# A change to a kernel

A Trainium2 kernel in raw Bass. Each change is traced through the code before it is run; then its result is given, and at the end why.

## The inputs

From the reference program:

~~~python
D_MODEL = 1024
BATCH = 1
SEQ = 256
DEPTH = 2
GRID_W = 64
CTX_LEN = 256
MLA_HEADS = 8
MLA_NOPE = 64
MLA_ROPE = 32
MLA_V = 64
MLA_Q_LORA = 256
MLA_KV_LORA = 128
MLA_SCALE = (MLA_NOPE + MLA_ROPE) ** -0.5
NA_HEADS = 4
NA_HEAD_DIM = 64
NA_WIN_R = 8
NA_WIN_C = 16
NA_COL_BLOCK = 16
NA_KEY_COLS = 32
NA_SCALE = NA_HEAD_DIM ** -0.5
FT_GROUPS = 4
FT_GROUP_DIM = 64
N_EXPERTS = 16
N_GROUPS = 4
EXPERTS_PER_GROUP = N_EXPERTS // N_GROUPS
TOP_K = 2
EXPERT_FF = 256
ROPE_THETA = 10000.0
NORM_EPS = 1e-6
Q_BLOCK = 128
NEG_INF = -1e30
N_BRANCH = 3
MLA_WIDTH = MLA_HEADS * MLA_V
NA_WIDTH = NA_HEADS * NA_HEAD_DIM
FT_WIDTH = FT_GROUPS * FT_GROUP_DIM
IN_SPLITS = (MLA_Q_LORA, MLA_KV_LORA, MLA_ROPE, NA_WIDTH, NA_WIDTH, NA_WIDTH, FT_WIDTH)
IN_WIDTH = sum(IN_SPLITS)
kernel_name = 'hybrid_mla_natten_fnet_groupmoe_block'
_drawn_inputs = setup_inputs
def setup_inputs(seed: int = 0) -> dict:
    key = jax.random.key(seed)
    ks = jax.random.split(key, 32)
    cnt = [0]
    def nrm(shape, scale):
        k = ks[cnt[0]]
        cnt[0] += 1
        return jax.random.normal(k, shape, jnp.float32) * scale
    D = D_MODEL
    L = DEPTH
    return {
        'x': nrm((BATCH, SEQ, D), 1.0),
        'c': nrm((BATCH, D), 1.0),
        'ctx': nrm((BATCH, CTX_LEN, D), 1.0),
        'c_ctx': nrm((D,), 1.0),
        'w_ada': nrm((L, D, 6 * D), 0.5 * D ** -0.5),
        'b_ada': nrm((L, 6 * D), 0.02),
        'norm1_g': 1.0 + nrm((L, D), 0.05),
        'norm2_g': 1.0 + nrm((L, D), 0.05),
        'w_in': nrm((L, D, IN_WIDTH), D ** -0.5),
        'q_norm_g': 1.0 + nrm((L, MLA_Q_LORA), 0.05),
        'w_q_up': nrm((L, MLA_Q_LORA, MLA_HEADS * (MLA_NOPE + MLA_ROPE)), MLA_Q_LORA ** -0.5),
        'kv_norm_g': 1.0 + nrm((L, MLA_KV_LORA), 0.05),
        'w_kv_up': nrm((L, MLA_KV_LORA, MLA_HEADS * (MLA_NOPE + MLA_V)), MLA_KV_LORA ** -0.5),
        'na_rpb': nrm((L, NA_HEADS, 2 * NA_WIN_R - 1, 2 * NA_WIN_C - 1), 0.1),
        'w_gate': nrm((L, D, N_BRANCH * D), D ** -0.5),
        'b_gate': nrm((L, N_BRANCH * D), 0.02),
        'w_br_mla': nrm((L, MLA_WIDTH, D), MLA_WIDTH ** -0.5),
        'w_br_na': nrm((L, NA_WIDTH, D), NA_WIDTH ** -0.5),
        'w_br_ft': nrm((L, FT_WIDTH, D), FT_WIDTH ** -0.5),
        'w_out': nrm((L, D, D), D ** -0.5),
        'router_w': nrm((D, N_EXPERTS), D ** -0.5),
        'router_bias': nrm((N_EXPERTS,), 0.01),
        'w_e_gate': nrm((L, N_EXPERTS, D, EXPERT_FF), D ** -0.5),
        'w_e_up': nrm((L, N_EXPERTS, D, EXPERT_FF), D ** -0.5),
        'w_e_down': nrm((L, N_EXPERTS, EXPERT_FF, D), EXPERT_FF ** -0.5),
        'final_norm_g': 1.0 + nrm((D,), 0.05),
    }
def setup_inputs(seed=0):
    import zlib
    import numpy as np
    out = dict(_drawn_inputs(seed))
    spreads = {}
    factors = {'q_norm_g': 6.754, 'kv_norm_g': 8.0, 'na_rpb': 8.0, 'b_gate': 5.925}
    for name, (base, spread) in spreads.items():
        noise = np.random.default_rng([zlib.crc32(name.encode()), seed]).standard_normal(out[name].shape)
        drawn = base * np.exp(spread * noise) if base else spread * noise
        out[name] = jnp.asarray(drawn.astype(out[name].dtype))
    for name, factor in factors.items():
        out[name] = (out[name] * factor).astype(out[name].dtype)
    return out
~~~

## The kernel

This version passes the check below. Parts that the changes do not touch are left out, as marked.

~~~python
from contextlib import ExitStack
import concourse.bass as bass
from concourse import mybir
import numpy as np
F32 = mybir.dt.float32
F32R = mybir.dt.float32r
ALU = mybir.AluOpType
ACT = mybir.ActivationFunctionType
AX = mybir.AxisListType.X
P = 128
D = 1024
KB = D // P
S_LAT = 256
S_CTX = 256
T = S_LAT + S_CTX
# ... lines 16 to 22 left out
N_EXP, N_GRP = 16, 4
PER_GRP = N_EXP // N_GRP
# ... lines 25 to 31 left out
CW = 256
# ... lines 33 to 35 left out
N_MERGE = D // CW
N_OUT = D // CW
# ... lines 38 to 41 left out
N_MIX = N_IN + N_UP + 4 * N_MERGE + N_OUT
V_BADA, V_N1, V_N2, V_BG, V_QG, V_KVG = 0, 48, 56, 64, 88, 90
V_LAYER = 91
V_C = DEPTH * V_LAYER
# ... lines 46 to 52 stand in the diff
        base = nc.sbuf_base + (-nc.sbuf_base) % 64
        at = [base]
        def place(name, shape, dt, off=None):
            size = 4 * int(np.prod(shape[1:]))
            o = at[0] if off is None else off
            if off is None:
                at[0] += size + (-size) % 32
            return nc.alloc_sbuf_tensor_at(name, shape, dt, offset=o)
# ... lines 61 to 64 left out
        xc = nc.alloc_sbuf_tensor_at("xc", [P, KB, T], F32, offset=h_at)
        xtok = nc.alloc_sbuf_tensor_at("xtok", [P, T // P, D], F32, offset=h_at + 4 * KB * T)
# ... lines 67 to 71 left out
        sq = place("sq", [P, 2, T], F32)
        rinv = place("rinv", [P, T], F32)
        vec = place("vec", [P, V_ALL], F32)
        ident = place("ident", [P, P], F32)
# ... lines 76 to 82 stand in the diff
        junk = place("junk", [P, 8], F32)
        of_stream = nc.alloc_sbuf_tensor_at("of_stream", [P, 8], F32R, offset=at[0] - 32)
        smx = place("smx", [P, 2, 8], F32)
        lower_of = place("lower_of", [P, 4, 4], F32)
        before = place("before", [P, P], F32)
# ... lines 88 to 91 left out
        A0 = at[0]
        K1 = 1024
# ... lines 94 to 111 left out
        fpq = [place("fpq", [P, 512], F32, A0 + 89 * K1), rinv]
# ... lines 113 to 119 left out
        htok_hi = place("htok_hi", [P, 4, D], F32R, A0)
        htok_lo = place("htok_lo", [P, 4, D], F32R, A0 + 16 * K1)
        y_hi = place("y_hi", [P, 4, D], F32R, A0)
        y_lo = place("y_lo", [P, 4, D], F32R, A0 + 16 * K1)
        yx_hi = nc.alloc_sbuf_tensor_at("yx_hi", [P, 3, D], F32R, offset=h_at)
        yx_lo = nc.alloc_sbuf_tensor_at("yx_lo", [P, 3, D], F32R, offset=h_at + 16 * K1)
# ... lines 126 to 129 left out
        rt = place("rt", [P, 14, 4, N_EXP], F32, R0)
        shw = place("shw", [P, 2, KB, N_EXP], F32, R0)
        pairs6 = place("pairs6", [P, 4, 4, 8], F32, R0 + 2 * 256)
# ... lines 133 to 147 stand in the diff
        gsl = place("gsl", [P, 7, 4], F32, S0 + 192)
        over = place("over", [P, 4, 3], F32, S0 + 320)
        ahead = place("ahead", [P, 4], F32, S0 + 384)
# ... lines 151 to 159 left out
        bank = [ctx.enter_context(nc.psum_tensor(f"bank{i}", [P, 512], F32)) for i in range(8)]
        def sem(name):
            return ctx.enter_context(nc.semaphore(name))
        full = [sem(f"bank_full{i}") for i in range(8)]
        free = [sem(f"bank_free{i}") for i in range(8)]
# ... lines 165 to 177 left out
        xc_done = sem("xc_done")
        z_done = sem("z_done")
        stream_done = sem("stream_done")
# ... lines 181 to 186 stand in the diff
        gxhi_done = sem("gxhi_done")
        spread_done = sem("spread_done")
        spread_used = sem("spread_used")
# ... lines 190 to 196 left out
        sum_done = sem("sum_done")
# ... lines 198 to 215 left out
        mlo_done = sem("mlo_done")
# ... lines 217 to 230 left out
        pick_done = sem("pick_done")
# ... lines 232 to 237 left out
        def results(n, banks=None, chunk=False):
            got = []
            for i in range(n):
                b = banks[i] if banks else turn[0] % 8
                if not banks:
                    turn[0] += 1
                got.append((b, held[b]))
                if chunk:
                    of_chunk[b].append(held[b])
                held[b] += 1
            return got
        def nth(b, was):
            return was + 1 - sum(n < was for n in of_chunk[b])
# ... lines 251 to 266 left out
        for l in range(DEPTH):
# ... lines 268 to 270 left out
            s["naq"] = results(2, chunk=True)
            s["qss"], s["kvss"] = results(1), results(1)
            s["nak"], s["navu"] = results(2, chunk=True), results(4, chunk=True)
            s["qup"], s["kup"], s["vup"], s["ftp"], s["fto"] = [], [], [], [], []
            for g in range(4):
                s["qup"] += results(1) + results(1, chunk=(g == 3))
                if g < n_ft:
                    s["ftp"] += results(1)
                if 1 <= g <= n_ft:
                    s["fto"] += results(1)
            s["kup"] += results(2)
            if n_ft == 4:
                s["fto"] += results(1)
            s["kup"] += results(1) + results(1, chunk=True)
            s["vup"] += results(3) + results(1, chunk=True)
            its = items(l)
            s["S"] = [results(2, [2 * (i % 2), 2 * (i % 2) + 1]) for i in range(len(its))]
            s["PT"] = [results(nk // 2, [4, 5]) for _, _, _, _, nk in its]
            s["O"] = [results(1, [6])[0] for i in range(len(its) // 2)]
# ... lines 290 to 294 left out
            for j in range(N_MERGE):
                gate, lead = results(6, chunk=True), results(2, chunk=True)
                c0, c1 = results(1, chunk=True) + results(1), results(2, chunk=True)
# ... lines 298 to 304 stand in the diff
            n_ext = nq // P - 1
            n_it = 4 * (4 + n_ext)
            s["n_ext"], s["n_it"] = n_ext, n_it
            s["warm"] = results(1, [1], chunk=True)
            s["rank"] = results(1, [0])
            s["ind"] = results(2, [0, 1]) if l == 0 else []
            s["gs"] = [results(1, [2 + kb % 6])[0] for kb in range(KB)]
            s["gsl"], s["row"] = results(1, [5]), results(1, [6])
            s["gu"] = [results(1, [i % 2], chunk=True)[0] for i in range(n_it)]
            s["hdT"] = [results(1, [2 + i % 2])[0] for i in range(n_it)]
            s["Y"] = [results(2, [4, 5], chunk=True) for u in range(4 + n_ext)]
            s["gx"] = [results(1, [6 + i % 2])[0] for i in range(KB)]
            s["back"] = [results(1, [6 + i % 2])[0] for i in range(KB - 2)]
            s["back"] += [results(1, [i % 2])[0] for i in range(2)]
            s["back"] += [results(1, [6 + i % 2])[0] for i in range(KB - 2)]
            plan.append(s)
        last_norm = results(2, chunk=True)
# ... lines 322 to 332 left out
        first = {}
# ... lines 334 to 405 left out
        def _(sp):
            sp.dma_start(vec[:], vecs).then_inc(vec_in, 16)
# ... lines 408 to 436 left out
        def _(pool):
            nc.gpsimd.memset(ident[:], 0.0).then_inc(consts, 1)
            nc.gpsimd.memset(ones[:], 1.0).then_inc(consts, 1)
# ... lines 440 to 442 left out
            nc.gpsimd.affine_select(out=ident[:], in_=ident[:], compare_op=ALU.not_equal, fill=1.0, base=0,
                                    pattern=[[-1, P]], channel_multiplier=1).then_inc(consts, 1)
            pool.wait_ge(consts, 4)
            nc.gpsimd.affine_select(out=before[:], in_=ones[:], compare_op=ALU.is_gt, fill=0.0, base=0,
# ... lines 447 to 451 left out
            nc.gpsimd.affine_select(out=lower_of[:], in_=ones[:, 0:16].rearrange("p (i j) -> p i j", j=4), compare_op=ALU.is_gt,
# ... lines 453 to 460 left out
            for l in range(DEPTH):
# ... lines 462 to 467 left out
                pool.dma_start(fd[:], dft[:, 1024:1280].rearrange("p (a n) -> p a n", a=2)).then_inc(cst_in[l], 16)
                pool.dma_start(nab[:], biases[l]).then_inc(nab_in[l], 16)
# ... lines 470 to 475 stand in the diff
        @block.scalar
        def _(act):
            n_sq = [0]
            n_norm = [0]
            def half_high(g):
# ... lines 481 to 485 left out
                nc.scalar.copy(w_hi[:, g % N_HI, :], raw[:, ring_slot[c], o:o + HALF]).then_inc(hi_done, 1)
# ... lines 487 to 491 left out
            def square(src):
# ... lines 493 to 495 left out
                nc.scalar.activation(sq[:, n % 2, 0:src.shape[-1]], src, ACT.Square).then_inc(sq_done, 1)
                n_sq[0] += 1
            def root(res, n, width):
                b, was = res
                act.wait_ge(full[b], nth(b, was))
                ins = nc.scalar.activation(rinv[:, 0:n], bank[b][:, 0:n], ACT.Sqrt, bias=eps[:, 0:1], scale=1.0 / width)
# ... lines 502 to 505 left out
            def norm_root(res, nt):
                act.wait_ge(sum_done, n_norm[0])
                nc.scalar.activation(rs[:, 0:nt // P], bank[res[0][0]][:, 0:nt // P], ACT.Sqrt, bias=eps[:, 0:1],
                                     scale=1.0 / D).then_inc(free[res[0][0]], 1)
            def block_square(kb, nt):
                if kb >= 2:
                    act.wait_ge(acc_done, acc_from(n_norm[0]) + max(kb - 2, 1))
                nc.scalar.activation(sq[:, kb % 2, 0:nt], x[:, kb, 0:nt], ACT.Square).then_inc(nsq_done, 1)
# ... lines 514 to 519 left out
            def mod_rows(g):
# ... lines 521 to 523 left out
                nc.scalar.copy(group_rows(g), bank[group_bank(g)][:]).then_inc(ada_rows, 1)
# ... lines 525 to 542 left out
            def token_block(l, kb, nt):
                b, was = plan[l]["tok"][kb]
                act.wait_ge(full[b], nth(b, was))
# ... lines 546 to 549 left out
            nc.scalar.activation(cs[:, 8:8 + KB * N_COND].rearrange("p (k n) -> p k n", n=N_COND)[:, :, 0:2],
                                 vec[:, V_C:V_C + 2 * KB].rearrange("p (k s) -> p k s", s=2), ACT.Silu).then_inc(cs_done, 1)
# ... lines 552 to 559 left out
            for l in range(DEPTH):
# ... lines 561 to 569 left out
                for i, (b, was) in enumerate(L["qlat"]):
                    nc.scalar.copy(lat[:, i, 0:nq], bank[b][:, 0:nq]).then_inc(lat_done, 1)
                    square(bank[b][:, 0:nq])
                    act.wait_ge(sq_done, n_sq[0])
                    act.sem_inc(free[b], 1)
                b, was = L["kvlat"][0]
                nc.scalar.copy(lat[:, 2, :], bank[b][:]).then_inc(lat_done, 1)
# ... lines 577 to 579 left out
                act.sem_inc(free[b], 1)
# ... lines 581 to 589 left out
                def lat_high(i):
                    n = nq if i < 2 else T
                    act.wait_ge(latn_done, 3 * l + i + 1)
                    nc.scalar.copy(lat_hi[:, i, 0:n], lat[:, i, 0:n]).then_inc(lathi_done, 1)
# ... lines 594 to 599 left out
                for i, (b, was) in enumerate(L["nak"]):
                    nc.scalar.copy(nak[:, i, :], bank[b][:]).then_inc(free[b], 1)
                high(s0 + 6)
                chunk_done(s0 + 5)
                for i in range(0, nq // P, 2):
                    b, was = L["navu"][i]
                    nc.scalar.copy(u[:, i, :], bank[b][:, CW:2 * CW]).then_inc(ua_done, 1)
                high(s0 + 7)
                for i in (0, 2):
                    b, was = L["navu"][i]
                    nc.scalar.copy(nav[:, i, :], bank[b][:, 0:CW]).then_inc(free[b], 1)
                def spectrum(g):
                    b, was = L["ftp"][g]
                    act.wait_ge(full[b], nth(b, was))
                    nc.scalar.copy(fpq[g % 2][:], bank[b][:]).then_inc(free[b], 1)
                def fourier_high(g):
                    b, was = L["fto"][g]
                    act.wait_ge(full[b], nth(b, was))
                    t0 = (g // 2) * S_LAT
                    nc.scalar.copy(o_sp[:, 6 + g % 2, 0, t0:t0 + S_LAT], bank[b][:, 0:S_LAT]).then_inc(ohi_done, 1)
                def keys(i):
                    b, was = L["kup"][i]
                    act.wait_ge(full[b], nth(b, was))
                    nc.scalar.copy(k[0:64, 2 * i, :], bank[b][0:64, :])
                    nc.scalar.copy(k[0:64, 2 * i + 1, :], bank[b][64:128, :]).then_inc(free[b], 1)
# ... lines 625 to 634 left out
                for i in (0, 2):
                    b, was = L["vup"][i]
                    act.wait_ge(full[b], nth(b, was))
                    nc.scalar.copy(v[:, i, :], bank[b][:]).then_inc(free[b], 1)
# ... lines 639 to 649 left out
                def turned(i):
                    for half, (b, was) in enumerate(L["PT"][i]):
                        act.wait_ge(full[b], nth(b, was))
                        nc.scalar.copy(probT[:, i % 2, 2 * half:2 * half + 2, :], bank[b][:].rearrange("p (k q) -> p k q", k=2))\
                          .then_inc(free[b], 1)
                def out_high(i):
                    kind, h, q0, k0, nk = its[i]
                    b, was = L["O"][i // 2]
                    act.wait_ge(full[b], nth(b, was))
                    ob = h // 2 + (0 if kind == "mla" else 4)
                    nc.scalar.copy(o_sp[:, ob, 0, q0:q0 + S_LAT], bank[b][:, 0:S_LAT]).then_inc(ohi_done, 1)
# ... lines 661 to 680 left out
                for j in range(N_MERGE):
                    M = L["merge"][j]
                    for a in range(3):
# ... lines 684 to 686 left out
                        for c in range(2):
                            b, was = M["gate"][2 * a + c]
                            if j > 0:
                                act.wait_ge(mlo_done, 2 * (N_MERGE * l + j))
                            col = lay + V_BG + 8 * a + 2 * j + c
                            nc.scalar.activation(g3[:, a, c, 0:nq], bank[b][:, 0:nq], ACT.Sigmoid,
                                                 bias=vec[:, col:col + 1]).then_inc(free[b], 1)
                    for c in range(2):
                        half_high(2 * s + 4 + c)
                        act.wait_ge(m_done, 2 * (N_MERGE * l + j) + c + 1)
                        nc.scalar.copy(m_hi[:, 2 * j + c, 0:nq], g3[:, 0, c, 0:nq]).then_inc(mhi_done, 1)
# ... lines 698 to 700 left out
                for j in range(N_OUT):
                    if j > 0:
                        block_squares(L["out"][j - 1], (2 * j - 2, 2 * j - 1), nq)
                    half_high(2 * s + 4)
                    if j > 0:
                        token_block(l, 2 * j - 2, nt)
# ... lines 707 to 718 stand in the diff
                preload(ACT.Sigmoid)
                act.wait_ge(z_done, l + 1)
                nc.scalar.activation(rt[:, 0, 0:nt, :], rt[:, 1, 0:nt, :], ACT.Sigmoid).then_inc(sc_done, 1)
# ... lines 722 to 729 left out
                half_high(2 * s + 5)
                n_it, n_ext = L["n_it"], L["n_ext"]
# ... lines 732 to 738 stand in the diff
                    return nc.scalar.activation(to[:, kb, 0:n], bank[b][:, 0:n], ACT.Identity, bias=mod[:, l, 24 + kb, 0:1])
                if ns == 2:
                    slot_rows(0, 0, 512)
                for kb in range(KB):
                    b, was = L["gs"][kb]
                    act.wait_ge(full[b], nth(b, was))
# ... lines 745 to 750 left out
                def extra_high(kb):
                    b, was = L["gx"][kb]
                    act.wait_ge(full[b], nth(b, was))
# ... lines 754 to 758 left out
                def hidden_high(i):
                    b, was = L["hdT"][i]
                    act.wait_ge(full[b], nth(b, was))
                    nc.scalar.copy(hdT_hi[:, i % 2, :], bank[b][:, 0:FF]).then_inc(hdhi_done, 1)
                def rows_high(u):
                    chunk_done(down_chunk(l, 4 * u + 3))
                    to = y_hi[:, u, :] if u < 4 else yx_hi[:, u - 4, :]
                    for c in range(2):
                        b, was = L["Y"][u][c]
                        nc.scalar.copy(to[:, c * 512:(c + 1) * 512], bank[b][:]).then_inc(yhi_done, 1)
                for i in range(n_it + 1):
# ... lines 770 to 791 left out
                    if i == 0:
                        b, was = L["row"][0]
                        act.wait_ge(full[b], nth(b, was))
                        nc.scalar.copy(sbr[:, 0:nq], bank[b][:, 0:nq]).then_inc(free[b], 1)
# ... lines 796 to 802 left out
        def _(dve):
            n_link = [0]
            def link(ins):
                n_link[0] += 1
                ins.then_inc(chain, 1)
                dve.wait_ge(chain, n_link[0])
# ... lines 809 to 819 left out
            def gather_square(n, kb, nt):
# ... lines 821 to 823 left out
                nc.vector.tensor_tensor(rinv[:, 0:nt], sq[:, 0, 0:nt] if kb == 1 else rinv[:, 0:nt], sq[:, kb % 2, 0:nt],
                                        ALU.add).then_inc(acc_done, 1)
# ... lines 826 to 834 left out
            def norm(l, nt):
# ... lines 836 to 883 left out
                dve.sem_inc(free[b], 1)
            def modulated(g):
                dve.wait_ge(ada_turned, g + 1)
                b = group_bank(g)
                if g < n_early:
                    for a, (l, c) in enumerate(pairs[g]):
                        o = l * V_LAYER + V_BADA + 2 * c
                        ins = nc.vector.tensor_tensor(mod[:, l, 2 * c:2 * c + 2, :],
                                                      bank[b][:, 4 * a:4 * a + 4].rearrange("p (m s) -> p m s", s=2),
                                                      vec[:, o:o + 2].rearrange("p (m o) -> p m o", o=1)
                                                      .to_broadcast([P, 2, 2]), ALU.add)
                else:
# ... lines 896 to 898 left out
                    for r in range(n):
                        ins = nc.vector.tensor_tensor(
                            mod[:, l, 2 * c + 4 * r:2 * c + 4 * r + 4, :],
                            bank[b][:, 0:8 * n].rearrange("p (a w) -> p a w", w=2 * n)[:, :, 2 * r:2 * r + 2],
                            vec[:, o + 4 * r:o + 4 * r + 4].rearrange("p (a o) -> p a o", o=1).to_broadcast([P, 4, 2]), ALU.add)
                ins.then_inc(ada_mod, 1)
            def coefficients(l, which, k0, k1):
                o = l * V_LAYER + V_N1 + 8 * which
                dve.wait_ge(ada_mod, k1 // 2 if (l, which) == (0, 0) else ada_upto[0 if which == 0 else l])
                link(nc.vector.scalar_tensor_tensor(
                    out=coef[:, l, which, k0:k1, :], in0=mod[:, l, 24 * which + 8 + k0:24 * which + 8 + k1, :], scalar=1.0,
# ... lines 910 to 918 stand in the diff
                gather_square(0, kb, T)
            norm(0, T)
            for l in range(DEPTH):
                nq = T if l == 0 else S_LAT
                L = plan[l]
                s0 = first["in", l]
# ... lines 925 to 932 left out
                link(nc.vector.tensor_tensor(tmp[0:64, 1, :], bank[b][64:128, :], rp[64:128, 1, :], ALU.mult))
                dve.sem_inc(free[b], 1)
                nc.vector.tensor_tensor(k[64:128, 0, :], tmp[0:64, 0, :], tmp[0:64, 1, :], ALU.add)\
# ... lines 936 to 939 left out
                link(nc.vector.reciprocal(rinv[:, 0:nq], rinv[:, 0:nq]))
                dve.wait_ge(lat_done, 3 * l + 3)
                for i in range(2):
                    nc.vector.scalar_tensor_tensor(out=lat[:, i, 0:nq], in0=lat[:, i, 0:nq],
                                                   scalar=vec[:, lay + V_QG + i:lay + V_QG + i + 1],
                                                   in1=rinv[:, 0:nq], op0=ALU.mult, op1=ALU.mult)\
# ... lines 946 to 955 left out
                nc.vector.scalar_tensor_tensor(out=lat[:, 2, :], in0=lat[:, 2, :],
                                               scalar=vec[:, lay + V_KVG:lay + V_KVG + 1],
                                               in1=rinv[:], op0=ALU.mult, op1=ALU.mult).then_inc(latn_done, 1)
# ... lines 959 to 972 left out
                def query(h):
                    b, was = L["qup"][h]
                    if h < HEADS - 1:
                        dve.wait_ge(full[b], nth(b, was))
# ... lines 977 to 987 left out
                def keys(i):
                    b, was = L["kup"][i]
                    if i == 1:
                        dve.wait_ge(full[b], nth(b, was))
# ... lines 992 to 1005 left out
                dve.wait_ge(full[b], nth(b, was))
# ... lines 1007 to 1013 left out
                def maxima(i):
# ... lines 1015 to 1018 left out
                    for qb in range(2):
                        b, was = L["S"][i][qb]
                        dve.wait_ge(full[b], nth(b, was))
# ... lines 1022 to 1067 left out
                for j in range(N_MERGE):
# ... lines 1069 to 1085 left out
                    def merged_low(c):
                        dve.wait_ge(mhi_done, 2 * (N_MERGE * l + j) + c + 1)
                        nc.vector.tensor_tensor(m_lo[:, 2 * j + c, 0:nq], g3[:, 0, c, 0:nq],
                                                m_hi[:, 2 * j + c, 0:nq].bitcast(F32), ALU.subtract)\
                          .then_inc(mlo_done, 1)
# ... lines 1091 to 1095 left out
                    dve.wait_ge(full[b], nth(b, was))
# ... lines 1097 to 1116 left out
                nc.vector.tensor_reduce(shift[:], shw[:].rearrange("p s k e -> p s e k"), AX, ALU.add).then_inc(shw_done, 1)
                n_norm = 2 * l + 1
                for j in range(N_OUT):
# ... lines 1120 to 1125 left out
                    for c in range(2):
                        b, was = L["out"][j][c]
                        if c == 0:
                            dve.wait_ge(full[b], nth(b, was))
                        else:
                            chunk_done(s)
                        for st in range(ns):
                            t = slice(st * S_LAT, (st + 1) * S_LAT)
                            ins = nc.vector.scalar_tensor_tensor(
                                out=x[:, 2 * j + c, t], in0=bank[b][:, t], scalar=mod[:, l, 16 + 2 * j + c, st:st + 1],
                                in1=x[:, 2 * j + c, t], op0=ALU.mult, op1=ALU.add)
                        ins.then_inc(free[b], 1)
                        dve.wait_ge(free[b], was + 1)
                        for st in range(ns):
                            t = slice(st * S_LAT, (st + 1) * S_LAT)
                            ins = nc.vector.tensor_scalar(xc[:, 2 * j + c, t], x[:, 2 * j + c, t],
                                                          coef[:, l, 1, 2 * j + c, st:st + 1], None, ALU.mult)
                        ins.then_inc(xc_done, 1)
                    if j == 1:
                        b, was = L["shift"]
                        dve.wait_ge(full[b], nth(b, was))
                        nc.vector.tensor_copy(shift[:], bank[b][:, 0:2 * N_EXP].rearrange("p (s e) -> p s e", e=N_EXP))\
                          .then_inc(free[b], 1)
                    s += 1
                dve.sem_inc(x_done, 1)
                n_it, n_ext = L["n_it"], L["n_ext"]
                def R(i):
                    return rt[:, i, 0:nt, :]
# ... lines 1154 to 1159 left out
                def tt(o, a, b_, op):
                    link(nc.vector.tensor_tensor(o, a, b_, op))
                def total(o, i):
# ... lines 1163 to 1170 stand in the diff
                nc.vector.tensor_tensor(by_stream, by_stream, shift[:, 0:ns, :].rearrange("p s (o e) -> p s o e", o=1)
                                        .to_broadcast([P, ns, nt // ns, N_EXP]), ALU.add).then_inc(z_done, 1)
                dve.wait_ge(sc_done, l + 1)
                tt(R(1), R(0), over_t(vec[:, V_RB:V_RB + N_EXP]), ALU.add)
                sel, pr = G(R(1)), pairs6[:, 0:nt]
                nc.vector.tensor_tensor(pr[:, :, :, 0:3], sel[:, :, :, 0:3], sel[:, :, :, 1:4], ALU.add)
                nc.vector.tensor_tensor(pr[:, :, :, 3:5], sel[:, :, :, 0:2], sel[:, :, :, 2:4], ALU.add)
                tt(pr[:, :, :, 5:6], sel[:, :, :, 0:1], sel[:, :, :, 3:4], ALU.add)
                link(nc.vector.tensor_reduce(H(6, 0, 4), pr[:, :, :, 0:6], AX, ALU.max))
                def beaten(o, v):
# ... lines 1181 to 1183 left out
                    tt(wins[:, 0:nt, :, 4:8], vj, vi, ALU.is_equal)
                    tt(wins[:, 0:nt, :, 4:8], wins[:, 0:nt, :, 4:8],
# ... lines 1186 to 1193 left out
                link(nc.vector.memset(cum[:, 0:4], 0.0))
                for t in range(nt):
                    ins = nc.vector.tensor_tensor(cum[:, 4 * t + 4:4 * t + 8], cum[:, 4 * t:4 * t + 4], gm[:, t, :], ALU.add)
# ... lines 1197 to 1204 left out
                dve.wait_ge(full[b], nth(b, was))
# ... lines 1206 to 1217 left out
                nc.vector.tensor_tensor(H(12, 0, 4), H(12, 0, 4), rank, ALU.add).then_inc(free[b], 1)
                dve.wait_ge(free[b], was + 1)
                tt(H(12, 0, 4), H(12, 0, 4), gm, ALU.mult)
                nc.vector.tensor_reduce(slot[:, 0:nt], H(12, 0, 4), AX, ALU.add).then_inc(slot_done, 1)
# ... lines 1222 to 1276 left out
                def unit_gates():
                    b, was = L["gsl"][0]
                    dve.wait_ge(full[b], nth(b, was))
# ... lines 1280 to 1312 left out
                def onto_x(m, b, was):
                    dve.wait_ge(full[b], nth(b, was))
# ... lines 1315 to 1359 left out
                dve.sem_inc(x_done, 1)
                dve.sem_inc(moe_end, 1)
# ... lines 1362 to 1369 left out
        def _(pe):
            n_sq = [0]
            def claim(res):
                b, was = res
                if was:
                    pe.wait_ge(free[b], was)
# ... lines 1376 to 1379 left out
            def sums(res, n_blocks, nt):
# ... lines 1381 to 1389 left out
                pe.sem_inc(full[b], 1)
            def norm_sum(res, n, nt):
# ... lines 1392 to 1402 left out
                ins.then_inc(sum_done, 1)
# ... lines 1404 to 1462 left out
            pe.wait_ge(pick_done, 1)
# ... lines 1464 to 1471 left out
            for l in range(DEPTH):
# ... lines 1473 to 1655 left out
                for j in range(N_MERGE):
# ... lines 1657 to 1662 left out
                    for half in range(2):
                        pe.wait_ge(lo_done, 2 * s + half + 1)
                        for c in range(2):
                            for a, (k0, k1) in (((0, (0, 4)),), ((1, (4, 6)), (2, (6, 8))))[half]:
                                b, was = M["br"][c][a]
                                claim((b, was))
# ... lines 1669 to 1676 left out
                nt, n_it, n_ext = nq // P, L["n_it"], L["n_ext"]
                n_unit, ns = 4 + n_ext, nq // S_LAT
                bs, wass = L["norm2"][0]
# ... lines 1680 to 1696 stand in the diff
                    claim((b, was))
                    pe.wait_ge(sh2_done, l + 1)
                    for kb in range(4):
                        ins = nc.tensor.matmul(bank[b][0:4, kb * P:(kb + 1) * P], sh2[:, 4 * a + kb, :].bitcast(F32), ident[:],
                                               start=True, stop=True)
                    ins.then_inc(full[b], 1)
                for j in range(N_OUT):
                    for res in L["out"][j]:
                        claim(res)
                    for a in range(2):
                        pe.wait_ge(lo_done, 2 * s + a + 1)
                        for c, (b, was) in enumerate(L["out"][j]):
                            for kb in range(4 * a, 4 * a + 4):
                                pe.wait_ge(mlo_done, 8 * l + kb + 1)
# ... lines 1711 to 1716 left out
                        if a == 0 and j == 1:
                            b, was = L["shift"]
                            claim((b, was))
                            pe.wait_ge(shw_done, l + 1)
                            nc.tensor.matmul(bank[b][:, 0:2 * N_EXP], ones[:], shift[:].rearrange("p s e -> p (s e)"),
                                             start=True, stop=True).then_inc(full[b], 1)
# ... lines 1723 to 1743 stand in the diff
                def filler(n):
                    for _ in range(n):
                        nc.tensor.matmul(bank[bw][:, 0:256], ident[:], xc[:, 0, 0:256], start=True, stop=True)
# ... lines 1747 to 1752 left out
                claim((b, was))
                pe.wait_ge(tables, 1)
                pe.wait_ge(cum_done, l + 1)
                nc.tensor.matmul(bank[b][:, 0:4 * nt + 4], ones[:],
                                 rt[:, 13, 0:4, :].rearrange("p t e -> p (t e)")[:, 0:4 * nt + 4], start=True, stop=True)
                nc.tensor.matmul(bank[b][:, 0:4 * nt], before[:], rt[:, 7, 0:nt, 0:4], start=False, stop=True,
                                 skip_group_check=True).then_inc(full[b], 1)
# ... lines 1760 to 1762 left out
                pe.sem_inc(free[bw], 1)
                t0 = 0 if l == 0 else 4
                def slot_rows(a, c0, c1):
                    b, was = L["ind"][a]
                    claim((b, was))
# ... lines 1768 to 1771 left out
                    for t in range(nt):
                        o = 2 + t // 2
                        ins = nc.tensor.matmul(bank[b][0:4, 0:c1 - c0], of_stream[:, o:o + 4], perm[:, t, c0:c1],
                                               start=(t == 0), stop=(t == nt - 1))
                    ins.then_inc(full[b], 1)
                def gather(res, h, kb, c0, c1, start):
                    b, was = res
                    for t in range(nt):
                        pe.wait_ge(htok_done if h is htok_hi else htlo_done, t0 + t + 1)
                        if start and c0 == 0:
                            pe.wait_ge(perm_done, t0 + t + 1)
                        last = ns == 1 and not start and t == nt - 1
                        ins = nc.tensor.matmul(bank[b][:, 0:c1 - c0], h[:, t, kb * P:(kb + 1) * P], perm[:, t, c0:c1],
# ... lines 1785 to 1787 left out
                def shifted(res, kb, c0, c1):
                    if ns == 1:
                        return
                    b, was = res
                    bi, wasi = L["ind"][c0 // 512]
                    pe.wait_ge(free[bi], wasi + 1)
                    for bh, wash in L["sh4"]:
                        pe.wait_ge(free[bh], wash + 1)
                    nc.tensor.matmul(bank[b][:, 0:c1 - c0], sh4[:, kb * P:(kb + 1) * P], in_slot[:, c0:c1],
                                     start=False, stop=True).then_inc(full[b], 1)
                def gathered_high(kb):
                    claim(L["gs"][kb])
                    gather(L["gs"][kb], htok_hi, kb, 0, 512, True)
                def gathered_low(kb):
                    gather(L["gs"][kb], htok_lo, kb, 0, 512, False)
# ... lines 1803 to 1814 left out
                def up(i, a):
# ... lines 1816 to 1818 left out
                    if a == 0:
                        claim((b, was))
# ... lines 1821 to 1937 left out
def _chunks(i):
    got = [_over_width(i["w_ada"][l]) for l in range(DEPTH)]
    for l in range(DEPTH):
# ... lines 1941 to 1947 left out
        got.append(_over_rows(w[:, n1:n2]))
        qu = i["w_q_up"][l].reshape(2, P, HEADS, NOPE + ROPE)
        qu = np.concatenate([qu, qu[..., NOPE:][..., swap]], 3).reshape(2, P, -1)
        got.append(qu.transpose(1, 0, 2).reshape(1, P, CH))
        kv = i["w_kv_up"][l].reshape(KV_LORA, HEADS, NOPE + VD)
        rest = np.zeros((P, HALF - HEADS * NOPE), np.float32)
        kv = np.concatenate([kv[..., :NOPE].reshape(P, -1), rest, kv[..., NOPE:].reshape(P, -1), rest], 1)
        got.append(kv.reshape(1, P, CH))
        gate = _over_width(i["w_gate"][l]).reshape(3, N_MERGE, P, CH)
        br = _over_width(np.concatenate([i["w_br_mla"][l], i["w_br_na"][l], i["w_br_ft"][l]], 0))
        for j in range(N_MERGE):
            got += [gate[:, j], br[j:j + 1]]
        got.append(_over_width(i["w_out"][l]))
        for e in range(N_EXP):
            up = np.concatenate([i["w_e_gate"][l, e], i["w_e_up"][l, e]], 1)
            got.append(up.reshape(2, 4, P, 2 * FF).transpose(0, 2, 1, 3).reshape(2, P, CH))
            got.append(i["w_e_down"][l, e].reshape(2, P, D).transpose(1, 0, 2).reshape(1, P, CH))
# ... lines 1965 to 1967 left out
def _vectors(i):
    cols = []
    for l in range(DEPTH):
        cols += [_columns(i[n][l]) for n in ("b_ada", "norm1_g", "norm2_g", "b_gate", "q_norm_g", "kv_norm_g")]
    cols.append(np.stack([_columns(i["c"][0]), _columns(i["c_ctx"])], 2).reshape(P, 2 * KB))
    cols.append(_columns(i["final_norm_g"]))
# ... lines 1974 to 1979 stand in the diff
    inv = 10000.0 ** (-np.arange(n, dtype=np.float32) / n)
    t = np.arange(S_LAT)
    ang = np.concatenate([(t // GRID_W)[:, None] * inv, (t % GRID_W)[:, None] * inv], 1).astype(np.float32).T
    cos = np.concatenate([np.concatenate([np.cos(ang)] * 2, 0), np.ones((ROPE, S_CTX))], 1)
    sin = np.concatenate([np.concatenate([-np.sin(ang), np.sin(ang)], 0), np.zeros((ROPE, S_CTX))], 1)
    by_head = np.concatenate([np.ones((NOPE, T)), cos, sin], 0) * MLA_SCALE
    return np.stack([by_head, np.concatenate([cos, cos, sin, sin], 0)], 1).astype(np.float32)
def _dft_tables():
# ... lines 1988 to 1995 left out
    return np.concatenate([tok] + feat, 1).astype(np.float32)
# ... lines 1997 to 2006 left out
    full = np.where(seen, rpb[:, :, dr, dc], np.float32(NEG))
# ... lines 2008 to 2027 left out
~~~

## The check

Each version is built for the chip and then run in the instruction-level simulator with its race detector on. The run must end, and the outputs must be finite and agree with the reference within bounds. A version can fail by a data race, a semaphore race, a deadlock, NaN or inf, wrong values, a read of memory that it has not written, or a refusal by the build. The simulator fills memory that was never written with NaN and refuses most reads of bytes that still belong to an earlier tile.

## Change 1, to the kernel above

~~~diff
--- before.py
+++ after.py
@@ -46,7 +46,7 @@
 V_FN = V_C + 2 * KB
 V_RB = V_FN + KB
 V_RW = V_RB + N_EXP + 2
-V_ALL = V_RW + KB * N_EXP
+V_ALL = V_RW + KB * N_EXP + 16
 def build(nc, wts, xin, vecs, rope, dft, biases, out):
     ctx = ExitStack()
     with ctx:
@@ -76,7 +76,7 @@
         ones = place("ones", [P, P], F32)
         eps = place("eps", [P, 8], F32)
         cs = place("cs", [P, 8 + KB * N_COND], F32)
-        pick = place("pick", [P, 8], F32)
+        pick = place("pick", [P, N_EXP], F32)
         mod = place("mod", [P, DEPTH, MOD, 2], F32)
         coef = place("coef", [P, DEPTH, 2, KB, 2], F32)
         rs = place("rs", [P, T // P], F32)
@@ -133,15 +133,16 @@
         wins = place("wins", [P, 4, 4, 8], F32, R0 + 4 * 256)
         shift = place("shift", [P, 2, N_EXP], F32, R0 + 14 * 256)
         sh2 = place("sh2", [P, KB, 4], F32R, R0 + 15 * 256)
-        sh4 = place("sh4", [4, D], F32R, A0 + 74 * K1)
+        sh4 = place("sh4", [P, D], F32R, A0 + 74 * K1)
         sbr = place("sbr", [P, T], F32, A0 + 78 * K1)
         s_act = place("s_act", [P, 2, FF], F32, A0 + 80 * K1)
+        lrow = place("lrow", [P, T], F32, A0 + 80 * K1)
         hid = place("hid", [P, 2, FF], F32, A0 + 82 * K1)
         diag = place("diag", [P, 4, P], F32, A0 + 82 * K1)
         hdT_hi = place("hdT_hi", [P, 2, FF], F32R, A0 + 84 * K1)
         hdT_lo = place("hdT_lo", [P, 2, FF], F32R, A0 + 86 * K1)
         slots = place("slots", [P, 7 * P], F32, A0 + 88 * K1)
-        in_slot = place("in_slot", [4, 7 * P], F32R, A0 + 88 * K1)
+        in_slot = place("in_slot", [P, 7 * P], F32R, A0 + 88 * K1)
         S0 = A0 + 88 * K1 + 3584
         g4 = place("g4", [P, 4, 4], F32, S0)
         g48 = place("g48", [P, 4, 8], F32R, S0 + 64)
@@ -181,6 +182,8 @@
         rs_done = sem("rs_done")
         shw_done = sem("shw_done")
         sh2_done = sem("sh2_done")
+        sh4_clear = sem("sh4_clear")
+        lrow_done = sem("lrow_done")
         cum_done = sem("cum_done")
         permx_done = sem("permx_done")
         gshi_done = sem("gshi_done")
@@ -298,7 +301,8 @@
                 s["merge"].append({"gate": gate, "br": [[lead[0]] + c0, [lead[1]] + c1]})
             s["shift"] = results(1, [6])[0]
             s["sh4"] = results(2, [6, 6]) if l == 0 else []
-            s["norm2"] = results(1, [7], chunk=True)
+            s["norm2"] = results(1, [6], chunk=True)
+            s["lrow"], s["logit"] = results(1, [7]), results(1, [7])
             s["out"] = [results(1, [2 * (j % 2)]) + results(1, [2 * (j % 2) + 1], chunk=True) for j in range(N_OUT)]
             s["tok"] = [results(1, [4 + kb % 2])[0] for kb in range(KB)]
             nq = T if l == 0 else S_LAT
@@ -470,6 +474,9 @@
                 pool.wait_ge(krope_done, l + 1)
                 nc.gpsimd.tensor_copy(k[64:128, 1:HEADS, :], k[64:128, 0:1, :].to_broadcast([64, HEADS - 1, T]))\
                   .then_inc(kcopy_done, 1)
+                if l == 0:
+                    pool.wait_ge(mlo_done, 2 * N_MERGE)
+                    nc.gpsimd.memset(sh4[:].bitcast(F32), 0.0).then_inc(sh4_clear, 1)
                 pool.wait_ge(x_done, 2 * l + 1)
                 nc.gpsimd.iota(slots[:], pattern=[[1, 7 * P]], base=0, channel_multiplier=0,
                                allow_small_or_imprecise_dtypes=True).then_inc(slots_in, 1)
@@ -707,12 +714,19 @@
                         token_block(l, 2 * j - 1, nt)
                     if ns == 2 and j >= 2:
                         b, was = L["sh4"][j - 2]
+                        act.wait_ge(sh4_clear, 1)
                         act.wait_ge(full[b], nth(b, was))
-                        nc.scalar.copy(sh4[:, (j - 2) * 512:(j - 1) * 512], bank[b][0:4, :]).then_inc(free[b], 1)
+                        nc.scalar.copy(sh4[0:4, (j - 2) * 512:(j - 1) * 512], bank[b][0:4, :]).then_inc(free[b], 1)
                     if j < N_OUT - 1:
                         half_high(2 * s + 5)
                         s += 1
                 block_squares(L["out"][N_OUT - 1], (KB - 2, KB - 1), nq)
+                b, was = L["lrow"][0]
+                act.wait_ge(full[b], nth(b, was))
+                act.wait_ge(mlo_done, 2 * N_MERGE * (l + 1))
+                nc.scalar.copy(lrow[:, 0:nq], bank[b][:, 0:nq]).then_inc(lrow_done, 1)
+                act.wait_ge(lrow_done, l + 1)
+                act.sem_inc(free[b], 1)
                 act.wait_ge(sum_done, n_norm[0])
                 nc.scalar.activation(rs[:, 0:nt], bank[L["norm2"][0][0]][:, 0:nt], ACT.Sqrt, bias=eps[:, 0:1],
                                      scale=1.0 / D).then_inc(rs_done, 1)
@@ -732,7 +746,7 @@
                 def slot_rows(a, c0, c1):
                     b, was = L["ind"][a]
                     act.wait_ge(full[b], nth(b, was))
-                    nc.scalar.copy(in_slot[:, c0:c1], bank[b][0:4, 0:c1 - c0]).then_inc(free[b], 1)
+                    nc.scalar.copy(in_slot[0:4, c0:c1], bank[b][0:4, 0:c1 - c0]).then_inc(free[b], 1)
                 def shifted(to, kb, b, n):
                     if ns == 2:
                         return nc.scalar.copy(to[:, kb, 0:n], bank[b][:, 0:n])
@@ -910,9 +924,9 @@
                     in1=vec[:, o + k0:o + k1].rearrange("p (k s) -> p k s", s=1).to_broadcast([P, k1 - k0, 2]),
                     op0=ALU.add, op1=ALU.mult))
             dve.wait_ge(consts, 4)
-            link(nc.vector.tensor_tensor(pick[:], ident[:, 0:8], ident[:, 32:40], ALU.add))
-            link(nc.vector.tensor_tensor(pick[:], pick[:], ident[:, 64:72], ALU.add))
-            nc.vector.tensor_tensor(pick[:], pick[:], ident[:, 96:104], ALU.add).then_inc(pick_done, 1)
+            link(nc.vector.tensor_tensor(pick[:], ident[:, 0:N_EXP], ident[:, 32:32 + N_EXP], ALU.add))
+            link(nc.vector.tensor_tensor(pick[:], pick[:], ident[:, 64:64 + N_EXP], ALU.add))
+            nc.vector.tensor_tensor(pick[:], pick[:], ident[:, 96:96 + N_EXP], ALU.add).then_inc(pick_done, 1)
             nc.vector.tensor_copy(of_stream[:, 2:7:2], ones[:, 0:3])
             nc.vector.tensor_scalar(of_stream[:, 3:6:2], ones[:, 0:2], 0.0, None, ALU.mult).then_inc(stream_done, 1)
             for kb in range(1, KB):
@@ -1163,8 +1177,10 @@
                     link(nc.vector.tensor_reduce(o, i, AX, ALU.add))
                 dve.wait_ge(rs_done, l + 1)
                 link(nc.vector.reciprocal(rs[:, 0:nt], rs[:, 0:nt]))
-                b, was = L["norm2"][0]
-                tt(R(1), bank[b][:, 16:16 + nt * N_EXP].rearrange("p (t e) -> p t e", e=N_EXP),
+                dve.sem_inc(free[L["norm2"][0][0]], 1)
+                b, was = L["logit"][0]
+                dve.wait_ge(full[b], nth(b, was))
+                tt(R(1), bank[b][:, 0:nt * N_EXP].rearrange("p (t e) -> p t e", e=N_EXP),
                    rs[:, 0:nt].rearrange("p (t o) -> p t o", o=1).to_broadcast([P, nt, N_EXP]), ALU.mult)
                 dve.sem_inc(free[b], 1)
                 by_stream = R(1).rearrange("p (s t) e -> p s t e", s=ns)
@@ -1680,17 +1696,29 @@
                 def token_block(kb):
                     b, was = L["tok"][kb]
                     claim((b, was))
-                    if kb == 0:
-                        claim((bs, wass))
                     pe.wait_ge(xc_done, KB * l + kb + 1)
                     for t in range(nt):
-                        ins = nc.tensor.matmul(bank[bs][:, 16 + t * N_EXP:16 + (t + 1) * N_EXP], xc[:, kb, t * P:(t + 1) * P],
-                                               vec[:, V_RW + kb * N_EXP:V_RW + (kb + 1) * N_EXP], start=(kb == 0 and t == 0),
-                                               stop=(kb == KB - 1 and t == nt - 1), skip_group_check=True)
-                    if kb == KB - 1:
-                        ins.then_inc(sum_done, 1)
+                        ins = nc.tensor.transpose(bank[b][:, t * P:(t + 1) * P], xc[:, kb, t * P:(t + 1) * P], ident[:])
+                    ins.then_inc(full[b], 1)
+                def logit_rows(a):
+                    b, was = L["lrow"][0]
+                    if a == 0:
+                        claim((b, was))
+                    pe.wait_ge(xc_done, KB * l + 4 * a + 4)
+                    for g in range(4):
+                        kb = 4 * a + g
+                        w = V_RW + kb * N_EXP
+                        ins = nc.tensor.matmul(bank[b][32 * g:32 * g + 32, 0:nq], vec[:, w:w + 32], xc[:, kb, 0:nq],
+                                               start=(a == 0), stop=(a == 1), skip_group_check=True)
+                    if a == 1:
+                        ins.then_inc(full[b], 1)
+                def logits_by_token():
+                    b, was = L["logit"][0]
+                    claim((b, was))
+                    pe.wait_ge(lrow_done, l + 1)
                     for t in range(nt):
-                        ins = nc.tensor.transpose(bank[b][:, t * P:(t + 1) * P], xc[:, kb, t * P:(t + 1) * P], ident[:])
+                        ins = nc.tensor.matmul(bank[b][:, t * N_EXP:(t + 1) * N_EXP], lrow[:, t * P:(t + 1) * P], pick[:],
+                                               start=True, stop=True)
                     ins.then_inc(full[b], 1)
                 def shift_rows(a):
                     b, was = L["sh4"][a]
@@ -1723,21 +1751,27 @@
                         if a == 0 and j > 0:
                             token_block(2 * j - 2)
                             token_block(2 * j - 1)
+                            if j == 2:
+                                logit_rows(0)
                             if ns == 2 and j >= 2:
                                 shift_rows(j - 2)
                     s += 1
-                def sums_of(part):
+                def sums_of(part, first=False):
                     for t in range(nt):
-                        nc.tensor.matmul(bank[bs][:, t:t + 1], part[:, t * P:(t + 1) * P], ones[:, 0:1], start=False,
-                                         stop=False, skip_group_check=True)
+                        ins = nc.tensor.matmul(bank[bs][:, t:t + 1], part[:, t * P:(t + 1) * P], ones[:, 0:1],
+                                               start=(first and t == 0), stop=False, skip_group_check=True)
+                    return ins
                 n = 2 * l + 1
+                claim((bs, wass))
                 pe.wait_ge(acc_done, acc_from(n + 1))
-                sums_of(rinv)
+                sums_of(rinv, True)
                 pe.wait_ge(nsq_done, KB * n + KB - 1)
                 sums_of(sq[:, 0, :])
                 token_block(KB - 2)
+                logit_rows(1)
                 pe.wait_ge(nsq_done, KB * n + KB)
-                sums_of(sq[:, 1, :])
+                sums_of(sq[:, 1, :]).then_inc(sum_done, 1)
+                logits_by_token()
                 token_block(KB - 1)
                 bw, wasw = L["warm"][0]
                 claim((bw, wasw))
@@ -1974,6 +2008,7 @@
     cols.append(np.tile(i["router_bias"][None], (P, 1)))
     cols.append(np.zeros((P, 2), np.float32))
     cols.append(i["router_w"].reshape(KB, P, N_EXP).transpose(1, 0, 2).reshape(P, -1))
+    cols.append(np.zeros((P, 16), np.float32))
     return np.concatenate(cols, 1)
 def _rope_table():
     n = ROPE // 4
~~~

### Trace

1. The hunks in order.
 - `V_ALL` and `_vectors` gain 16 zero columns, so `vec` grows by 64 bytes per partition.
 - `pick` goes from 8 to `N_EXP` = 16 columns, and the DVE lines that build it widen.
 - `sh4` and `in_slot` go from 4 to 128 partitions at the same offsets. `lrow` [P,512] is new, over `s_act` at A0+80K.
 - Semaphores `sh4_clear` and `lrow_done` are new.
 - `norm2` moves from bank 7 to bank 6. `lrow` and `logit` are new results on bank 7.
 - Pool clears `sh4` in layer 0. ACT copies go to `sh4[0:4]` and `in_slot[0:4]`, and ACT copies logit rows to `lrow`.
 - DVE frees `norm2` separately and reads logits from `logit`.
 - PE replaces the per-token logit matmuls by `logit_rows` (four column tiles) and `logits_by_token`, and `sums_of` now opens its own group.

2. `vec` bounds. In `logit_rows`, `w = V_RW + kb * N_EXP` and the stationary is `vec[:, w:w + 32]`. For kb=0 it spans V_RW..+32, so its last 16 columns belong to kb=1. For kb=7 it spans V_RW+112..V_RW+144, and V_RW+144 is exactly `V_ALL` (128+16). The appended `np.zeros((P, 16))` fills the tail, in the same order as the constants. No NaN enters here.

3. Arithmetic of the logits. With a=0 the four matmuls write quadrants g=0..3 with kb=0..3. With a=1 the same quadrants get kb=4..7. Partition 32g+e for e<16 then holds the sum over kb=g and g+4 for expert e. Partitions 32g+16..31 hold products of the next block's weights with this block's data: finite, but unwanted. `pick[p,e]` is the sum of `ident` at columns e, 32+e, 64+e and 96+e, hence 1 only where p mod 32 = e < 16, and zero on the unwanted rows. `lrow[:, t*P:(t+1)*P]` transposed times `pick` gives [128 tokens, 16], summed over the quadrants. The value is the full logit.

4. PSUM bits for those matmuls. Could `start=(a == 0)` in quadrant 1 destroy quadrant 0? The Trainium skill's PSUM page says a first matmul clears the bits of the bank only on the quadrants it writes. M=32 at partition 32g is one quadrant, so the four groups are independent. With a=1 the bits are set and the product adds. In `logits_by_token` each t has `start=True`, which clears bits in the whole bank but not data; nothing accumulates later, so columns 0..16nt-1 all survive. The output is 512 columns at most, one bank.

5. Completion of `logit_rows`. Only the g=3 matmul with a=1 carries `then_inc(full[b], 1)`. The TensorE page states that matmuls complete in program order, even over packed tiles, so one increment covers all four.

6. Bank 6 accounting. Allocation order is `shift`, `sh4` twice (layer 0), `norm2`, later `row`. PE order is shift at j=1, `shift_rows` at j=2 and 3, then `claim((bs, wass))` after the loop. The orders match. `norm2` stays chunk=True, correct because it raises `sum_done`, not `full`. Its free is `dve.sem_inc(free[L["norm2"][0][0]], 1)`, after `rs_done` and the linked reciprocal, so ACT's read is over.

7. Bank 7 accounting. `lrow` is claimed at j=2 and gets one `full`. ACT frees it after waiting on its own `lrow_done`. `logit` claims after that and gets one `full`; DVE waits for it and frees after the linked multiply. Neither is chunk, so `nth` counts one increment each. `gs` on banks 6 and 7 comes later in both plan and code.

8. `sums_of`. `sums_of(rinv, True)` starts only at t=0; that clears the bank's bits, so t=1..3 overwrite their own columns. `sq[:, 0, :]` and `sq[:, 1, :]` then add. `sum_done` rides on the last t of the last part. No matmul has `stop=True` any more; does that leave the result unreadable? The PSUM page measures `last_mm` as having no effect on hardware. Every one carries `skip_group_check=True`, so the group check is switched off on these calls; what else a builder does with an unclosed group is not printed.

9. Deadlock at the end of the out loop. PE: sums of `rinv`, sums of sq 0, `token_block(6)`, `logit_rows(1)` waiting xc_done KB*l+8, nsq_done KB*n+8, sums of sq 1, then `logits_by_token` waiting lrow_done l+1. ACT: `block_squares` of the last pair, then full of `lrow`, the copy, then `sum_done`. The squares ACT owes precede its wait, and the PE sums precede PE's wait on ACT. `token_block(6)` claims bank 4, freed by ACT's `token_block(l, 2j-2)` at j=3 (kb=4). No cycle.

10. `lrow` bytes, A0+80K..82K. ACT waits `mlo_done` 2*N_MERGE*(l+1) = 8 or 16, so merge temporaries are finished. The `full` it waited for follows all out matmuls on PE, so an out operand there would also have been read. Later `s_act` writes follow from logits through DVE, hence after PE's read. In layer 0 and 1 the columns read, 0:nq, are those written.

11. `sh4` clear. Pool waits mlo_done 8 and writes A0+74K..78K on all partitions, which can now be as early as out j=0 rather than at j=2. Could `m_hi` or `m_lo` lie there? Both are read in full at every j including 3, while the passing ACT copies into rows 0:4 of these bytes are issued at j=2 and j=3, so live out operands likely do not share them. Merge-phase readers precede the last `merged_low`. Placements of `g3` and the others are left out. ACT waits `sh4_clear` 1 before its copy, so the four rows are not zeroed again. Pool's wait depends on nothing later on Pool; `slots` iota follows.

12. `in_slot` rows 4..127. `shifted` reads `in_slot[:, c0:c1]` over 128 partitions, but ACT writes only rows 0:4. Who wrote the rest? Pool's iota wrote `slots[:]`, [P, 7P], at the same offset A0+88K, values 0..895. Finite, and multiplied by `sh4` rows that are exactly zero. Ordering: `slots_in` feeds the permutation, which feeds `slot_rows`, and `shifted` waits `free` of `ind` and of both `sh4` results. These bytes are written under the name `slots` and read under `in_slot`; a check by allocated name could object, while one by bytes finds them written.

13. F32R operands. `memset(sh4[:].bitcast(F32), 0.0)` and the F32 iota feed an F32R matmul, while `of_stream` is zeroed by a DVE multiply into F32R. A builder that asks every producer of an F32R operand to write F32R would refuse here. The Trainium skill does not say that such a rule exists. Zero and integers below 1024 lose nothing to rounding anyway.

14. `pick` elsewhere. Its use after `pe.wait_ge(pick_done, 1)` is left out. The modulation reads widths of `2 * n` that vary by group, which points to slices of `pick`; its first eight columns are unchanged.

15. Weighing. Values, bank counts and waits close. The riskiest new access is the read of `in_slot[4:128]` against cleared `sh4`, closed by the iota into `slots[:]` and the wait on `free[bi]`. What stays open is a builder rule on F32R producers or aliased names, which would show as a refusal. The forecast is a pass, with refusal as the main alternative.

Verdict before the run: it passes the check (chance of passing: 60 in 100).

### Result

The version read memory that it had not written, or went out of bounds.

~~~text
RuntimeError: Attempt to read data for sbuf tensor in_slot_126 (id: 83) accessed memory that's potentially conflicting with
  - slots_125 (line 60, 
~~~

## Trying a fix

Step 12 found this: `in_slot_126` (id 83) is the operand read, `slots_125` the name still owning rows 4 to 127; its "(line 60, " is cut off there. A repair must write those rows under `in_slot`, finite, after `slots` is consumed; ACT's `slot_rows` already stands there.

~~~diff
--- before.py
+++ after.py
@@ -184,4 +184,5 @@
         sh2_done = sem("sh2_done")
         sh4_clear = sem("sh4_clear")
+        in_slot_filled = sem("in_slot_filled")
         lrow_done = sem("lrow_done")
         cum_done = sem("cum_done")
@@ -747,4 +748,6 @@
                     b, was = L["ind"][a]
                     act.wait_ge(full[b], nth(b, was))
+                    nc.scalar.copy(in_slot[:, c0:c1], ones[:, 0:1].to_broadcast([P, c1 - c0])).then_inc(in_slot_filled, 1)
+                    act.wait_ge(in_slot_filled, a + 1)
                     nc.scalar.copy(in_slot[0:4, c0:c1], bank[b][0:4, 0:c1 - c0]).then_inc(free[b], 1)
                 def shifted(to, kb, b, n):
~~~

ACT now writes all 128 rows under `in_slot`, waits, then overwrites rows 0:4, and `shifted` waits for the `free` that follows. The ones meet zero rows of `sh4`, so sums stay. The count assumes one call for each `a`, in order, in layer 0 only; the second call is left out. The new risk is a reader of `slots` not ordered before the wider write. A pass is likelier than not. Chance of passing: 70 in 100.

The patched version passed the check.

The pass confirms that rows 4 to 127, written under `in_slot`, close the refused read; the patched version was not run on a chip. The patch removes the refused read and keeps the wide `in_slot` and `sh4`, for one more ACT write and wait per `slot_rows` call. By the code it only satisfies the check: the ones meet the same zero rows of `sh4` that the iota values met, so the sums are the same with and without it. "A repair must write those rows" is too strong: `shifted` could read only rows 0:4 of both. One call per `a` was a guess at left-out lines.

## Why change 1 failed

The check decides the case: it "refuses most reads of bytes that still belong to an earlier tile". Before the change `in_slot` had 4 partitions, and ACT's copy wrote every row that `shifted` read.

By the code a chip would not be harmed: the stale rows hold finite iota values 0 to 895 and meet `sh4` rows that were cleared to zero, so they add nothing. That is not run.

The trace in hindsight. Step 12 asked the right question, then left it with "a check by allocated name could object, while one by bytes finds them written". Step 15 took that as closed "by the iota into `slots[:]`". The assumption was that finite bytes written under another name satisfy the check. Its printed text, `slots` and `in_slot` placed at one offset, and the ACT copy limited to `0:4` settle the case before any run. Step 15 also filed the alias risk as a build refusal; it is a refused read in the simulator.

The concern of step 13, a `memset` through `bitcast(F32)` feeding an F32R operand, is no fault for this check: the patched version keeps that memset and passes. The bank counts, semaphore counts and logit arithmetic of steps 2 to 9 hold on recount.

To carry over. When a tensor that shares its offset with another is widened in partitions, compare the rows its readers take with the rows written under its own name. For most reads, the matmul's read of `in_slot` here among them, finite values left there by the other name do not satisfy this simulator, even where zero weights cancel them.
